# A change to a kernel

A Trainium2 kernel in Tile for eight cores. Each change is traced through the code before it is run; then its result is given, and at the end why.

## The inputs

From the reference program:

~~~python
D_MODEL = 2048
BATCH = 1
SEQ = 256
DEPTH = 2
MLSTM_HEADS = 4
MLSTM_V_DIM = D_MODEL // (2 * MLSTM_HEADS)
MLSTM_QK_DIM = MLSTM_V_DIM // 2
MLSTM_CHUNK = 64
CONV_WIDTH = 4
HEAD_DIM = 64
ATTN_HEADS = D_MODEL // (2 * HEAD_DIM)
KV_HEADS = 4
WINDOW = 128
ATTN_BLOCK = WINDOW
D_FF = 4 * D_MODEL
NORM_EPS = 1e-6
N_MOD = 6
MLSTM_QK_W = MLSTM_HEADS * MLSTM_QK_DIM
MLSTM_V_W = MLSTM_HEADS * MLSTM_V_DIM
ATTN_Q_W = ATTN_HEADS * HEAD_DIM
ATTN_KV_W = KV_HEADS * HEAD_DIM
D_MIX = MLSTM_V_W + ATTN_Q_W
IN_SIZES = (MLSTM_QK_W, MLSTM_QK_W, MLSTM_V_W, MLSTM_V_W, MLSTM_HEADS, MLSTM_HEADS, ATTN_Q_W, ATTN_KV_W, ATTN_KV_W)
D_IN = sum(IN_SIZES)
kernel_name = 'hymba_mlstm_swa_sink_alibi_sandwich_adaln'
_drawn_inputs = setup_float32
def setup_float32(seed: int = 0) -> dict:
    key = jax.random.key(0)
    ks = jax.random.split(key, 24)
    nrm = jax.random.normal
    L = DEPTH
    def gain(k, shape):
        return 1.0 + 0.05 * nrm(k, shape, jnp.float32)
    return {
        'x': nrm(ks[0], (BATCH, SEQ, D_MODEL), jnp.float32),
        'c': nrm(ks[1], (BATCH, D_MODEL), jnp.float32),
        'w_ada': 0.5 * D_MODEL ** -0.5 * nrm(ks[2], (L, D_MODEL, N_MOD * D_MODEL), jnp.float32),
        'b_ada': 0.02 * nrm(ks[3], (L, N_MOD * D_MODEL), jnp.float32),
        'g_pre_mix': gain(ks[4], (L, D_MODEL)),
        'g_post_mix': gain(ks[5], (L, D_MODEL)),
        'g_pre_mlp': gain(ks[6], (L, D_MODEL)),
        'g_post_mlp': gain(ks[7], (L, D_MODEL)),
        'w_in': D_MODEL ** -0.5 * nrm(ks[8], (L, D_MODEL, D_IN), jnp.float32),
        'conv_w': CONV_WIDTH ** -0.5 * nrm(ks[9], (L, CONV_WIDTH, 2 * MLSTM_QK_W), jnp.float32),
        'conv_b': 0.02 * nrm(ks[10], (L, 2 * MLSTM_QK_W), jnp.float32),
        'b_i': 0.1 * nrm(ks[11], (L, MLSTM_HEADS), jnp.float32),
        'b_f': jnp.linspace(3.0, 6.0, MLSTM_HEADS, dtype=jnp.float32)[None, :] + 0.1 * nrm(ks[12], (L, MLSTM_HEADS), jnp.float32),
        'g_mlstm_head': gain(ks[13], (L, MLSTM_HEADS, MLSTM_V_DIM)),
        'g_attn_out': gain(ks[14], (L, ATTN_Q_W)),
        'attn_sinks': 0.5 * nrm(ks[15], (L, ATTN_HEADS), jnp.float32),
        'w_out': D_MIX ** -0.5 * nrm(ks[16], (L, D_MIX, D_MODEL), jnp.float32),
        'w_up': D_MODEL ** -0.5 * nrm(ks[17], (L, D_MODEL, D_FF), jnp.float32),
        'w_down': D_FF ** -0.5 * nrm(ks[18], (L, D_FF, D_MODEL), jnp.float32),
    }
def setup_float32(seed=0):
    import zlib
    import numpy as np
    out = dict(_drawn_inputs(seed))
    spreads = {}
    factors = {'g_post_mlp': 2.854,
     'conv_b': 8.0,
     'b_i': 64.0,
     'g_mlstm_head': 21.615,
     'g_attn_out': 11.638,
     'g_post_mix': 2.751,
     'attn_sinks': 3.57}
    for name, (base, spread) in spreads.items():
        noise = np.random.default_rng([zlib.crc32(name.encode()), seed]).standard_normal(out[name].shape)
        drawn = base * np.exp(spread * noise) if base else spread * noise
        out[name] = jnp.asarray(drawn.astype(out[name].dtype))
    for name, factor in factors.items():
        out[name] = (out[name] * factor).astype(out[name].dtype)
    return out
def setup_inputs():
    return {k: jnp.asarray(v).astype(jnp.bfloat16) for k, v in setup_float32(0).items()}
~~~

## The kernel

This version passes the check below. Parts that the changes do not touch are left out, as marked.

~~~python
import re
import numpy as np
from concourse import mybir
import concourse.bass as bass
BF = mybir.dt.bfloat16
F32 = mybir.dt.float32
ALU = mybir.AluOpType
AF = mybir.ActivationFunctionType
AX = mybir.AxisListType
A8 = ("core_a", "core_b", "hbm")
G8 = [list(range(8))]
NK = 16
EPS = 1e-6
def input_shard_spec():
    return {
        "c": (None, A8),
        "w_ada": (None, A8, None),
        "w_out": (None, None, A8),
        "w_up": (None, None, A8),
        "w_down": (None, A8, None),
        "b_i": (None, ("core_a", "core_b")),
        "b_f": (None, ("core_a", "core_b")),
# ... lines 23 to 50 left out
LIM = 4
SLACK = 0.25
WARM = (2, 0.03)
class _Plan:
    def __init__(self):
        self.ev, self.procs, self.n = {}, [], 0
        self.free, self.eng = {}, {}
        self.t, self.worked, self.last = 0.0, False, None
        self.dma, self.ends = 0.0, []
        self.phases = 0
        self.done = []
        self.lim, self.lat = LIM, 1.0
        self.used = set()
    def op(self, eng, cost):
        if self.last is None:
            dep = 0.0
        elif self.last == eng:
            dep = 0.0 if eng == "PE" else 0.1
        else:
            dep = 0.2 if self.last == "PE" else 0.14
        st = max(self.t + dep, self.eng.get(eng, 0.0))
        self.last = eng
        self.eng[eng] = self.t = st + cost
        self.worked = True
        self.used.add(eng)
    def load(self, us):
        self.dma = max(self.t + 0.7, self.dma) + us
        self.ends.append(self.dma)
        return self.dma + self.lat
    def next_load(self):
        return self.ends[-self.lim] + 1.0 if len(self.ends) >= self.lim else self.t + 0.1
    def send(self, us):
        self.dma = max(self.t + 0.9, self.dma) + us
        return self.dma + 0.6
    def spawn(self, gen, prio=0.0):
        self.procs.append([self.t, prio, self.n, gen, None, False, self.last, None])
        self.n += 1
    def set(self, name, dt=0.0):
        self.ev[name] = self.t + dt
    def phase(self):
        self.phases += 1
        return -1.0 + 0.01 * self.phases
    def at(self, name, t):
        self.ev[name] = t
        print('PLD', name, round(t - 1.0, 2), flush=True)
    def rel(self, tag):
        self.free[tag].append(self.t)
    def run(self):
        while self.procs:
            ready = []
            for p in self.procs:
                t, w = p[0], p[4]
                if w is not None:
                    if w[0] == "+":
                        if not self.free[w[1:]]:
                            continue
                        t = max(t, min(self.free[w[1:]]))
                    elif w not in self.ev:
                        continue
                    else:
                        t = max(t, self.ev[w])
                ready.append((max(t, self.eng.get(p[7], 0.0)), p[1], p[2], t, p))
            assert ready, [p[4] for p in self.procs]
            lo = min(ready)[0]
            _, _, _, t, p = min((r[1], r[0], r[2], r[3], r[4]) for r in ready if r[0] <= lo + SLACK)
            w = p[4]
            if w is not None and w[0] == "+":
                f = self.free[w[1:]]
                f.remove(min(f))
            p[4] = None
            self.cur = p
            self.t, self.worked, self.last = t, False, p[6]
            self.used = set()
            self.nx = None
            try:
                r = next(p[3])
            except StopIteration:
                self.procs.remove(p)
                continue
            p[6] = self.last
            p[5] = self.used == {"PE"} or (p[5] and not self.used)
            p[7] = self.nx or ("PE" if p[5] else None)
            if isinstance(r, str):
                p[0], p[4] = self.t, r
            elif isinstance(r, list):
                p[0] = max(self.t, r[0])
            elif isinstance(r, tuple):
                p[0] = self.t
            else:
                p[0] = self.t + (r if r > 2.0 or not self.worked else 0.0)
class _Eng:
    def __init__(self, plan, eng, kind):
        self._plan, self._eng, self._kind = plan, eng, kind
# ... lines 144 to 178 left out
def kernel(tc, ins, outs):
    ET = mybir.EngineType
    with tc.manual_schedule(engines={ET.PE, ET.Activation, ET.DVE, ET.SP}):
        _body(tc, ins, outs)
def _body(tc, ins, outs):
    nc = tc.nc
    plan = _Plan()
    V, S = _Eng(plan, nc.vector, "DVE"), _Eng(plan, nc.scalar, "ACT")
    PE, GP, SP = _Eng(plan, nc.tensor, "PE"), _Eng(plan, nc.gpsimd, "Pool"), nc.sync
# ... lines 188 to 207 left out
    RING = 22
    plan.free = {"mx": [0.0] * 7, "ring": [0.0] * RING}
    bulk = []
    def load(out, in_):
        i = SP.dma_start(out=out, in_=in_)
        if len(bulk) >= plan.lim:
            tc.add_manual_dep(i.ins, bulk[-plan.lim].ins.name,
                              mybir.DependencyInfo(mybir.DependencyClass.Sync, mybir.DependencyReason.DATA),
                              reason="throttle")
        bulk.append(i)
    xown = [ap_.tile([16, 2048], BF, name=f"xown{h}", tag=f"rmix{h}") for h in range(2)]
    consts = cp.tile([128, 384], F32, name="consts")
    rowsc = cp.tile([2, 128], BF, name="rowsc")
    rows1a = cp.tile([32, 128], BF, name="rows1a")
    rows1b = cp.tile([96, 128], BF, name="rows1b")
    rows2 = cp.tile([20, 128], BF, name="rows2")
    rowsb = [cp.tile([96, 128], BF, name=f"rowsb{l}") for l in range(2)]
    convb = cp.tile([1, 2, 2, 128], BF, name="convb")
    tab = cp.tile([128, 2, 512], BF, name="tab")
    sel = sp.tile([8, 5, 128], F32, name="sel", tag="t5_1")
    F32R = mybir.dt.float32r
    selr = cp.tile([8, 5, 128], F32R, name="selr")
    gb = cp.tile([128, 2, 2], BF, name="gb")
    snk = cp.tile([128, 2, 2], BF, name="snk")
# ... lines 232 to 235 left out
    def grow(t, nm):
        GP.dma_start(out=t, in_=ins[nm].rearrange("l (k p) -> (l k) p", p=128))
    def brow(l):
        GP.dma_start(out=rowsb[l][:], in_=ins["b_ada"][l].rearrange("(k p) -> k p", p=128))
# ... lines 240 to 255 left out
    RATE = 0.36
    def ld(us, *pieces):
        for out, in_ in pieces:
            load(out, in_)
            d = plan.load(us / len(pieces))
            yield [plan.next_load()]
        return d
    def loader():
        yield 1.5
        def ring(shape, name):
            return wp.tile(shape, BF, name=name, tag="ring", bufs=RING)
        def adas(l, i0, i1):
            src = ins["w_ada"][l].rearrange("(k p) c -> p k c", p=128)
            for i in range(2 * i0, 2 * i1):
                yield "+ring"
                t = ring([128, 2, 1024], f"ada{l}_{i}")
                d = yield from ld(1.58, *((t[:, k, :], src[:, k, 1024 * i:1024 * i + 1024]) for k in range(2)))
                ada[(l, i)] = t
                plan.at(f"ada{l}_{i}", d)
        def win(l):
# ... lines 276 to 279 left out
            n = wp.tile([128, 16, 264], BF, name=f"wn{l}", tag="wn")
            g8 = wp.tile([128, 16, 2, 4], BF, name=f"wg{l}", tag="wg")
            def cols(nms):
                for nm in nms:
                    off, idx = {"q": (0, head), "k": (512, head), "a": (3080, pid), "o": (2048, pid)}[nm]
                    t = wp.tile([128, 16, 128], BF, name=f"w{nm}{l}", tag=f"w{nm}")
                    d = yield from ld(2.9, *((t[:, k:k + 4, :], src[:, k:k + 4, bass.ds(idx * 128 + off, 128)])
                                             for k in (0, 4, 8, 12)))
                    r[nm] = t
                    plan.at(f"w{nm}{l}", d)
# ... lines 290 to 299 left out
        def wout(l):
            r = W[("out", l)] = []
            src = ins["w_out"][l].rearrange("(k p) c -> p k c", p=128)
            for k in (1, 0):
                yield "+ring"
                t = ring([128, 8, 256], f"wout{l}_{k}")
                d = yield from ld(1.6, *((t[:, j:j + 4, :], src[:, 8 * k + j:8 * k + j + 4, :]) for j in (0, 4)))
                r.insert(0, t)
                plan.at(f"wout{l}_{k}", d)
        def up(l):
            r = W[("up", l)] = []
            src = ins["w_up"][l].rearrange("(k p) c -> p k c", p=128)
            for i in range(8):
                yield "+ring"
                r.append(ring([128, 2, 1024], f"up{l}_{i}"))
                d = yield from ld(1.6, *((r[-1][:, j, :], src[:, 2 * i + j, :]) for j in range(2)))
                plan.at(f"up{l}_{i}", d)
        def down(l):
            r = W[("down", l)] = []
            src = ins["w_down"][l].rearrange("(k p) c -> p k c", p=128)
            for i in range(8):
                yield "+ring"
                r.append(ring([128, 2048], f"dn{l}_{i}"))
                d = yield from ld(1.6, *((r[-1][:, j:j + 1024], src[:, i, j:j + 1024]) for j in (0, 1024)))
                plan.at(f"dn{l}_{i}", d)
# ... lines 325 to 341 left out
            yield from extra
        def chain(*g):
            for x in g:
                yield from x
        yield from adas(0, 0, 2)
        SP.dma_start(out=tab[:], in_=d_tab[bass.ds(pid, 1)].rearrange("a p b f -> (a p) b f"))
        yield from win(0)
        SP.dma_start(out=sel[:], in_=d_sel[:, :, :])
        plan.lat = -1.5
        yield from adas(0, 2, 4)
        yield from weave(chain(wout(0), up(0)), adas(0, 4, 5), 1)
        yield from down(0)
        yield from adas(0, 5, 6)
        yield from adas(1, 0, 3)
        yield from win(1)
        plan.lim = LIM - 1
        yield from adas(1, 3, 5)
        yield from chain(wout(1), up(1))
        yield from weave(down(1), adas(1, 5, 6), 2)
    ident = consts[:, 0:128]
    triu = consts[:, 128:256]
    mask = consts[:, 256:384]
    identb = cp.tile([128, 128], BF, name="identb")
    onesf = cp.tile([128, 128], F32, name="onesf")
    V.memset(onesf[:], 1.0)
    onesb = cp.tile([128, 128], BF, name="onesb")
    V.memset(onesb[:], 1.0)
    epst = cp.tile([128, 1], F32, name="epst")
    V.memset(epst[:], EPS)
    zcol = cp.tile([128, 1], F32, name="zcol")
    V.memset(zcol[:], 0.0)
    onet = cp.tile([128, 1], F32, name="onet")
    V.memset(onet[:], 1.0)
    raw = cp.tile([128, 2, 260], BF, name="raw")
    kq = cp.tile([128, 2, 256], BF, name="kq")
    vm = cp.tile([128, 2, 128], BF, name="vm")
    vz = cp.tile([128, 2, 2, 192], BF, name="vz")
    kaT = cp.tile([128, 256], BF, name="kaT")
    qz = [cp.tile([128, 2, 128], BF, name=f"qz{h}") for h in range(2)]
    V.memset(raw[:], 0.0)
    V.memset(vz[:], 0.0)
    vf = vz[:].rearrange("p b j c -> p b (j c)")
    for h in range(2):
        V.memset(qz[h][:], 0.0)
    lf = cp.tile([128, 2], F32, name="lf")
    gcl = cp.tile([128, 2], F32, name="gcl")
    Mb = [cp.tile([128, 128], F32, name=f"Mb{h}") for h in range(2)]
    gbf = cp.tile([128, 2, 2], F32, name="gbf")
    nsnk = cp.tile([128, 2, 2], F32, name="nsnk")
    cols2 = cp.tile([128, 20], F32, name="cols2")
    cact = cp.tile([128, 2], BF, name="cact")
    mods = [cp.tile([128, 6, 16], F32, name=f"mod{l}") for l in range(2)]
    bada = [cp.tile([128, 96], F32, name=f"bada{l}") for l in range(2)]
    gcol = cp.tile([128, 4, 2, 16], F32, name="gcol")
    diag = [[cp.tile([128, 4, 128], BF, name=f"dg{l}{j}") for j in range(2)] for l in range(2)]
    prod = [cp.tile([128, 4, 16, 16], BF, name=f"prod{h}") for h in range(2)]
    xT = [cp.tile([128, 16, 16], F32, name=f"xT{h}") for h in range(2)]
    S1a = [cp.tile([128, 16], F32, name=f"S1a{l}") for l in range(2)]
    S1m = [cp.tile([128, 16], F32, name=f"S1m{l}") for l in range(2)]
    Ga = [cp.tile([128, 16], F32, name=f"Ga{l}") for l in range(2)]
    Gm = [cp.tile([128, 16], F32, name=f"Gm{l}") for l in range(2)]
    V.tensor_copy(identb[:], ident)
    def rstd(out, in_, n, tmp):
        S.activation(out=tmp, in_=in_, func=AF.Ln, scale=1.0 / n, bias=epst[0:in_.shape[0], 0:1])
        S.activation(out=out, in_=tmp, func=AF.Exp, scale=-0.5)
    def sigmoid(out, xm, tmp):
        S.activation(out=tmp, in_=xm, func=AF.Exp, scale=-1.0)
        S.activation(out=tmp, in_=tmp, func=AF.Ln, bias=onet[:, 0:1])
        S.activation(out=out, in_=tmp, func=AF.Exp, scale=-1.0)
    def exchange(out, in_, stream, us, **kw):
        with tc.collective(replica_groups=G8, shared_outs=[out], sems=1, stream=stream) as cc:
            inc = cc.remote_dma_broadcast_einops(out, in_, remote_sem=cc.sems[0], **kw)
            cc.wait_inc(cc.sems[0], inc, acquire=[out])
        return [plan.send(us)]
    def pre_c():
        plan.nx = "PE"
        yield 2.5
        plan.nx = "PE"
        yield "+mx"
        p = px.tile([128, 2], BF, name="p2c", tag="mx")
        PE.transpose(p[:], rowsc[:], identb[0:2, 0:2])
        plan.nx = "DVE"
        yield 0.3
        ccol = cp.tile([128, 2], F32, name="ccol")
        V.tensor_copy(ccol[:], p[:])
        plan.rel("mx")
        cs = cp.tile([128, 2], F32, name="cs")
        V.tensor_scalar(out=cs[:], in0=ccol[:], scalar1=-40.0, scalar2=None, op0=ALU.max)
        plan.nx = "ACT"
        yield 0.3
        sigmoid(cs[:], cs[:], cs[:])
        plan.nx = "DVE"
        yield 1.0
        V.tensor_tensor(out=cact[:], in0=ccol[:], in1=cs[:], op=ALU.mult)
        plan.set("cact", 0.2)
    def pre_a():
        plan.nx = "PE"
        yield 7.0
        plan.nx = "PE"
        yield "+mx"
        p = px.tile([128, 32], BF, name="pg0", tag="mx")
        PE.transpose(p[:], rows1a[:], identb[0:32, 0:32])
        plan.nx = "PE"
        yield "+mx"
        p2 = px.tile([128, 96], BF, name="pba0", tag="mx")
        PE.transpose(p2[:], rowsb[0][:], identb[0:96, 0:96])
        plan.nx = "DVE"
        yield 0.3
        V.tensor_copy(gcol[:, 0].rearrange("p b c -> p (b c)"), p[:])
        V.tensor_copy(bada[0][:], p2[:])
        plan.rel("mx")
        plan.rel("mx")
    def pre_s():
        plan.nx = "ACT"
        yield [40.0]
        S.copy(selr[:], sel[:])
    def pre_b():
        plan.nx = "PE"
        yield 17.5
        plan.nx = "PE"
        yield "+mx"
        p = px.tile([128, 20], BF, name="p2", tag="mx")
        PE.transpose(p[:], rows2[:], identb[0:20, 0:20])
        plan.nx = "DVE"
        yield 0.3
        V.tensor_copy(cols2[:], p[:])
        plan.rel("mx")
        V.tensor_copy(gbf[:], gb[:].rearrange("p j l -> p l j"))
        V.tensor_scalar(out=nsnk[:], in0=snk[:], scalar1=-1.0, scalar2=None, op0=ALU.mult)
        plan.set("gbf", 0.1)
        def diags(l):
            for j in range(2):
                for w in range(4):
                    c = 8 * j + 4 * l + w
                    (V if l == 0 else GP).tensor_scalar(
                        out=diag[l][j][:, w, :], in0=identb[:], scalar1=cols2[:, c:c + 1],
                        scalar2=None, op0=ALU.mult)
                plan.nx = "PE"
                yield 0.6
            plan.set(f"diag{l}", 0.1)
        plan.nx = "PE"
        yield 0.5
        yield from diags(0)
        grow(rows1b[0:32, :], "g_post_mix")
        grow(rows1b[32:64, :], "g_pre_mlp")
        grow(rows1b[64:96, :], "g_post_mlp")
        brow(1)
        plan.set("rows1b", 8.0)
        plan.nx = "PE"
        yield "rows1b"
        plan.nx = "PE"
        yield "+mx"
        pt = px.tile([128, 96], BF, name="pg", tag="mx")
        PE.transpose(pt[:], rows1b[:], identb[0:96, 0:96])
        plan.nx = "PE"
        yield "+mx"
        p2 = px.tile([128, 96], BF, name="pba1", tag="mx")
        PE.transpose(p2[:], rowsb[1][:], identb[0:96, 0:96])
        plan.nx = "DVE"
        yield 0.3
        V.tensor_copy(gcol[:, 1:4].rearrange("p a b c -> p (a b c)"), pt[:])
        V.tensor_copy(bada[1][:], p2[:])
        plan.rel("mx")
        plan.rel("mx")
        plan.set("gcol")
        yield [66.0]
        plan.cur[1] = 1.0
        yield from diags(1)
    def der_scale(dst, l, i, g):
        V.scalar_tensor_tensor(out=dst[:], in0=mods[l][:, i, :], scalar=1.0, in1=gcol[:, g, l, :],
                               op0=ALU.add, op1=ALU.mult)
    def der_gate(dst, l, i, g):
        V.tensor_tensor(out=dst[:], in0=mods[l][:, i, :], in1=gcol[:, g, l, :], op=ALU.mult)
    def mod_group(*chunks):
        n = 16 * len(chunks)
        l0, i0 = chunks[0]
        tag = f"{l0}_{i0}"
        pm = None
        for q, (l, i) in enumerate(chunks):
            for half in range(2):
                plan.nx = "PE"
                yield f"ada{l}_{2 * i + half}"
                w = ada[(l, 2 * i + half)]
                if pm is None:
                    plan.nx = "PE"
                    yield "+mx"
                    pm = px.tile([128, 96], F32, name=f"pm{tag}", tag="mx")
                for c in range(8):
                    o = 16 * q + 8 * half + c
                    for k in range(2):
                        mm(pm[:, o:o + 1], lhsT=w[:, k, 128 * c:128 * c + 128], rhs=cact[:, k:k + 1],
                           start=k == 0, stop=k == 1)
                plan.nx = "PE"
                yield (0.42,)
                plan.rel("ring")
        snd = sp.tile([128, 64], F32, name=f"ms{tag}", tag="msnd")
        V.tensor_copy(snd[:, 0:n], pm[:, 0:n])
        plan.rel("mx")
        rcvt = cp.tile([128, 8, 64], F32, name=f"mr{tag}", tag="mr")
        rcv = rcvt[:].rearrange("p r f -> p (r f)")[:, 0:8 * n].rearrange("p (r f) -> p r f", r=8)
        plan.nx = "DVE"
        yield exchange(rcv, snd[:, 0:n], "M", 0.0114 * n, repeat="R p f -> S p R f")
        q = 0
        for l in range(2):
            ii = [i for ll, i in chunks if ll == l]
            if ii:
                a, b = 16 * ii[0], 16 * ii[-1] + 16
                m = mods[l][:].rearrange("p i f -> p (i f)")[:, a:b]
                V.tensor_reduce(out=m, in_=rcv[:, :, q:q + b - a].rearrange("p r f -> p f r"), axis=AX.X, op=ALU.add)
                V.tensor_tensor(out=m, in0=m, in1=bada[l][:, a:b], op=ALU.add)
                q += b - a
        for l, i in chunks:
            if (l, i) == (0, 2) or (l, i) == (1, 0):
                plan.nx = "DVE"
                yield "gcol"
            if i == 1:
                der_scale(S1a[l], l, 1, 0)
            elif i == 2:
                der_gate(Ga[l], l, 2, 1)
            elif i == 4:
                der_scale(S1m[l], l, 4, 2)
            elif i == 5:
                der_gate(Gm[l], l, 5, 3)
            plan.set(f"mod{l}_{i}", 0.2)
    def modproc():
        yield "cact"
        yield from mod_group((0, 0), (0, 1))
        yield from mod_group((0, 2), (0, 3), (0, 4))
        yield from mod_group((0, 5), (1, 0), (1, 1))
        yield from mod_group((1, 2), (1, 3), (1, 4))
        yield from mod_group((1, 5))
    def pre_h(h, out):
        plan.nx = "PE"
        yield 3.0 + 0.8 * h
        plan.nx = "PE"
        yield "+mx"
        po = px.tile([128, 16, 16], BF, name=f"po{h}", tag="mx")
        for k in range(16):
            PE.transpose(po[:, k, :], xown[h][:, 128 * k:128 * k + 128], identb[0:16, 0:16])
        plan.nx = "DVE"
        yield 1.0
        V.tensor_copy(xT[h][:], po[:])
        plan.rel("mx")
        yield 0.5
        yield from prenorm(0, h, S1a[0], mods[0][:, 0, :], "mod0_1", out)
    PN = 1.06
    SUB = (-1.5, -0.5)
    def mixer(l, h, hk, out):
        st = "AB"[h]
        L = f"{l}{h}"
        pt = {}
        T = {}
        plan.cur[1] = plan.phase()
        def tpart(i):
            nm = "qkao"[i]
            plan.nx = "PE"
            yield f"w{nm}{l}"
            w = W[("in", l)][nm]
            if i != 1:
                plan.nx = "PE"
                yield "+mx"
                pt[i] = px.tile([128, 2 if i == 0 else 1, 128], F32, name=f"pt{i}{L}", tag="mx")
            po = pt[0][:, 1, :] if i == 1 else pt[i][:, 0, :]
            for k0 in (0, 8):
                for k in range(k0, k0 + 8):
                    mm(po, lhsT=w[:, k, :], rhs=hk(k), start=k == 0, stop=k == NK - 1)
                plan.nx = "PE"
                yield (PN / 2,)
        def npart(hn):
            plan.nx = "DVE"
            yield f"wn{l}"
            w = W[("in", l)]["n"]
            if not h:
                V.tensor_copy(w[:, :, 256:258].unsqueeze(3), W[("in", l)]["g"][:, :, :, bass.ds(vhead, 1)])
                plan.nx = "PE"
                yield 0.1
            plan.nx = "PE"
            yield "+mx"
            pn = T["pn"] = px.tile([128, 264], F32, name=f"pn{L}", tag="mx")
            for k0 in (0, 8):
                for k in range(k0, k0 + 8):
                    mm(pn[:, 0:258], lhsT=hn(k), rhs=w[:, k, 0:258], start=k == 0, stop=k == NK - 1)
                plan.nx = "PE"
                yield (PN,)
            T["pn_left"] = 2
            plan.spawn(gates(), SUB[h])
            plan.spawn(nat(), SUB[h])
        def used(key):
            T[key] -= 1
            if not T[key]:
                plan.rel("mx")
        def gates():
            pn = T["pn"]
            z = sp.tile([128, 8], F32, name=f"gz{h}")
            plan.nx = "DVE"
            yield 0.3
            plan.nx = "DVE"
            yield "gbf"
            V.tensor_tensor(out=z[:, 0:2], in0=pn[:, 256:258], in1=gbf[:, l, :], op=ALU.add)
            used("pn_left")
            plan.nx = "ACT"
            yield 0.3
            S.activation(out=z[:, 2:3], in_=z[:, 1:2], func=AF.Abs)
            S.activation(out=z[:, 3:4], in_=z[:, 2:3], func=AF.Exp, scale=-1.0)
            S.activation(out=z[:, 4:5], in_=z[:, 3:4], func=AF.Ln, bias=onet[:, 0:1])
            plan.nx = "DVE"
            yield 1.0
            V.scalar_tensor_tensor(out=lf[:, h:h + 1], in0=z[:, 1:2], scalar=0.0, in1=z[:, 4:5],
                                   op0=ALU.min, op1=ALU.subtract)
            lfb = sp.tile([128, 2, 128], F32, name=f"lfb{h}")
            V.tensor_copy(lfb[:, 0, :], lf[:, h:h + 1].to_broadcast([128, 128]))
            if h:
                V.tensor_copy(lfb[:, 1, :], lf[:, 0:1].to_broadcast([128, 128]))
            plan.nx = "PE"
            yield 0.4
            plan.nx = "PE"
            yield "+mx"
            pg = px.tile([128, 3, 128], F32, name=f"pgt{L}", tag="mx")
            mm(pg[:, 0, 0:1], lhsT=triu, rhs=lf[:, h:h + 1], start=True, stop=h == 0)
            if h:
                mm(pg[:, 0, 0:1], lhsT=onesf[:], rhs=lf[:, 0:1], start=False, stop=True)
            mm(pg[:, 1, :], lhsT=lfb[:, 0, :], rhs=triu, start=True, stop=h == 0)
            if h:
                mm(pg[:, 1, :], lhsT=lfb[:, 1, :], rhs=onesf[:], start=False, stop=True)
            plan.nx = "DVE"
            yield 0.5
            V.tensor_tensor(out=gcl[:, h:h + 1], in0=z[:, 0:1], in1=pg[:, 0, 0:1], op=ALU.subtract)
            gbc = sp.tile([128, 128], F32, name=f"gbc{h}")
            V.tensor_copy(gbc[:], gcl[:, h:h + 1].to_broadcast([128, 128]))
            plan.nx = "PE"
            yield 0.5
            mm(pg[:, 2, :], lhsT=gbc[:], rhs=ident, start=True, stop=True)
            plan.nx = "DVE"
            yield 0.5
            V.tensor_tensor_scan(out=Mb[h][:], data0=pg[:, 2, :], data1=zcol[:].to_broadcast([128, 128]),
                                 initial=0.0 if h == 0 else Mb[0][:, 127:128], op0=ALU.max, op1=ALU.max)
            E = T["E"] = sp.tile([128, 2, 128], F32, name=f"E{h}", tag=f"u{h}")
            dd = sp.tile([128, 128], F32, name=f"dd{h}", tag=f"dd{h}")
            V.scalar_tensor_tensor(out=dd[:], in0=Mb[h][:], scalar=gcl[:, h:h + 1], in1=mask,
                                   op0=ALU.subtract, op1=ALU.max)
            em = T["em"] = sp.tile([128, 128], F32, name=f"em{h}")
            V.tensor_tensor(out=em[:], in0=pg[:, 1, :], in1=Mb[h][:], op=ALU.add)
            plan.rel("mx")
# ... lines 685 to 689 left out
            S.activation(out=em[:], in_=em[:], func=AF.Exp, scale=-1.0)
            plan.set(f"E{L}", 0.7)
        def nat():
            pn = T["pn"]
            plan.nx = "DVE"
            yield 0.3
            kan = sp.tile([128, 2, 64], BF, name=f"kan{h}")
# ... lines 697 to 702 left out
            pk = px.tile([128, 128], BF, name=f"pk{L}", tag="mx")
# ... lines 704 to 709 left out
            plan.rel("mx")
            plan.set(f"kaT{L}", 0.3)
        def conv():
            plan.nx = "ACT"
# ... lines 714 to 722 left out
            pc = px.tile([128, 2, 128], F32, name=f"pc{L}", tag="mx")
# ... lines 724 to 730 left out
            xm = sp.tile([128, 2, 128], F32, name=f"xm{h}")
# ... lines 732 to 743 left out
            pS = px.tile([128, 2, 128], F32, name=f"pS{L}", tag="mx")
# ... lines 745 to 752 left out
            Pt = sp.tile([128, 2, 128], BF, name=f"Ptm{h}")
# ... lines 754 to 760 left out
            pnd = px.tile([128, 2, 128], F32, name=f"pnd{L}", tag="mx")
# ... lines 762 to 767 left out
            dn = sp.tile([128, 128], F32, name=f"dn{h}", tag=f"dd{h}")
# ... lines 769 to 772 left out
            rc = sp.tile([128, 128], F32, name=f"rc{h}")
# ... lines 774 to 779 left out
            hr = T["hr"] = sp.tile([128, 128], F32, name=f"hr{h}")
# ... lines 781 to 784 left out
            S.activation(out=T["sq"][:, 0, :], in_=hr[:], func=AF.Square)
            plan.set(f"hr{L}", 0.3)
        def attn():
            plan.nx = "ACT"
# ... lines 789 to 800 left out
            ps = px.tile([128, 2, 256], F32, name=f"ps{L}", tag="mx")
# ... lines 802 to 808 left out
            mx = sp.tile([128, 8, 2], F32, name=f"mxs{h}")
            V.tensor_reduce(out=mx[:, 0, :], in_=ps[:, :, 0:nk], axis=AX.X, op=ALU.max)
            V.scalar_tensor_tensor(out=mx[:, 2, :], in0=mx[:, 0, :], scalar=-1.0, in1=nsnk[:, l, :],
                                   op0=ALU.mult, op1=ALU.min)
            V.tensor_tensor(out=mx[:, 3, :], in0=mx[:, 2, :], in1=nsnk[:, l, :], op=ALU.subtract)
            plan.nx = "ACT"
            yield 1.5
            pr = sp.tile([128, 2, 256], BF, name=f"pr{h}")
            for j in range(2):
                S.activation(out=pr[:, j, 0:nk], in_=ps[:, j, 0:nk], func=AF.Exp, bias=mx[:, 2, j:j + 1],
                             accum_out=mx[:, 4, j:j + 1])
            plan.rel("mx")
            S.activation(out=mx[:, 5, :], in_=mx[:, 3, :], func=AF.Exp)
            plan.nx = "DVE"
            yield 1.0
            V.tensor_tensor(out=mx[:, 6, :], in0=mx[:, 4, :], in1=mx[:, 5, :], op=ALU.add)
            V.reciprocal(out=mx[:, 7, :], in_=mx[:, 6, :])
            for j in range(2):
                V.tensor_scalar(out=pr[:, j, 0:nk], in0=pr[:, j, 0:nk], scalar1=mx[:, 7, j:j + 1],
                                scalar2=None, op0=ALU.mult)
            plan.nx = "PE"
            yield 0.7
            plan.nx = "PE"
            yield "+mx"
            pp = px.tile([128, 2, 2, 128], BF, name=f"pp{L}", tag="mx")
            for j in range(2):
                for b in range(h + 1):
                    PE.transpose(pp[:, j, b, :], pr[:, j, 128 * b:128 * b + 128], identb[:])
            plan.nx = "ACT"
            yield 0.4
            prT = sp.tile([128, 2, 2, 128], BF, name=f"prT{h}")
            S.copy(prT[:, :, 0:h + 1, :], pp[:, :, 0:h + 1, :])
            plan.rel("mx")
            plan.nx = "PE"
            yield 0.6
            plan.nx = "PE"
            yield "+mx"
            pa = px.tile([128, 128], F32, name=f"pa{L}", tag="mx")
            n = 0
            for j in range(2):
                for b in range(h + 1):
                    mm(pa[:], lhsT=vf[:, b, 128 * j:128 * j + 128], rhs=prT[:, j, b, :], start=n == 0, stop=n == 2 * h + 1)
                    n += 1
            plan.nx = "ACT"
            yield 0.4
            S.activation(out=T["sq"][:, 1, :], in_=pa[:], func=AF.Square)
            S.activation(out=T["mix"][:, 1, :], in_=pa[:], func=AF.Copy, scale=cols2[:, 18 + l:19 + l])
            plan.rel("mx")
            plan.set(f"att{L}", 0.4)
        def ogate():
            plan.nx = "DVE"
            yield 0.1
            og = T["og"] = sp.tile([128, 128], F32, name=f"og{h}")
            V.tensor_scalar(out=og[:], in0=pt[3][:, 0, :], scalar1=-40.0, scalar2=None, op0=ALU.max)
            plan.rel("mx")
            plan.nx = "ACT"
            yield 1.0
            sigmoid(og[:], og[:], og[:])
            plan.set(f"og{L}", 0.9)
        T["sq"] = sp.tile([128, 2, 128], BF, name=f"sqm{h}")
        T["mix"] = sp.tile([128, 2, 128], BF, name=f"mix{h}")
        t_h = plan.t
        hc = ap_.tile([128, 16, 128], BF, name=f"hc{h}", tag=f"bufx{h}")
        for f, k0, k1 in ((V.tensor_copy, 0, 5), (S.copy, 5, 11), (GP.tensor_copy, 11, 16)):
            f(hc[:, k0:k1, :].rearrange("p k (r t) -> p k r t", r=8),
              hk.full[:, :, k0:k1, :].rearrange("p r k t -> p k r t"))
            plan.t, plan.last = t_h, None
        def hn(k):
            return hc[:, k, :]
        plan.nx = "DVE"
        yield 0.9
        yield from npart(hn)
        yield from tpart(0)
        yield from tpart(1)
        plan.spawn(conv(), SUB[h])
        yield from tpart(2)
        plan.spawn(attn(), SUB[h])
        yield from tpart(3)
        if h and l == 0:
            plan.set("m1done")
        plan.spawn(ogate(), SUB[h])
        plan.cur[1] = -1.6 + 0.1 * h
        plan.nx = "DVE"
        yield f"hr{L}"
        plan.nx = "DVE"
        yield f"og{L}"
        mix, sq = T["mix"], T["sq"]
        V.scalar_tensor_tensor(out=mix[:, 0, :], in0=T["hr"][:], scalar=cols2[:, 16 + l:17 + l],
                               in1=T["og"][:], op0=ALU.mult, op1=ALU.mult)
        plan.nx = "PE"
        yield f"att{L}"
        plan.nx = "PE"
        yield "+mx"
        pst = px.tile([1, 256], F32, name=f"pst{L}", tag="mx")
        mm(pst[:], lhsT=onesb[:, 0:1], rhs=sq[:].rearrange("p a b -> p (a b)"), start=True, stop=True)
        plan.nx = "ACT"
        yield 0.3
        sst = sp.tile([1, 256], F32R, name=f"sst{h}")
        S.copy(sst[:], pst[:])
        plan.rel("mx")
        rst = cp.tile([8, 256], F32R, name=f"rst{L}", tag=f"rst{h}")
        rmix = ap_.tile([128, 8, 2, 128], BF, name=f"rmix{L}", tag=f"rmix{h}")
        rv = rmix[:].rearrange("p r a b -> p r (a b)")
        with tc.collective(replica_groups=G8, shared_outs=[rst[:], rv], sems=2, stream=st + "m") as cc:
            i0 = cc.remote_dma_broadcast_einops(rst[:], sst[:], remote_sem=cc.sems[0],
                                                repeat="R p f -> S (R p) f")
            i1 = cc.remote_dma_broadcast_einops(rv, mix[:].rearrange("p a b -> p (a b)"),
                                                remote_sem=cc.sems[1], repeat="R p f -> S p R f")
            cc.wait_inc(cc.sems[0], i0, acquire=[rst[:]])
            cc.wait_inc(cc.sems[1], i1, acquire=[rv])
        t_rst = plan.send(0.03)
        t_rmix = plan.send(1.46)
        plan.nx = "PE"
        yield [t_rst]
        plan.nx = "PE"
        yield "+mx"
        pr4 = px.tile([128, 4, 128], F32, name=f"pr4{L}", tag="mx")
        plan.nx = "PE"
        yield "+mx"
        pr1 = px.tile([128, 128], F32, name=f"pr1{L}", tag="mx")
        mm(pr1[:], lhsT=selr[:, 4, :], rhs=rst[:, 128:256], start=True, stop=True)
        for m in range(4):
            mm(pr4[:, m, :], lhsT=selr[:, m, :], rhs=rst[:, 0:128], start=True, stop=True)
        plan.nx = "ACT"
        yield 0.6
        rs = sp.tile([128, 5, 128], F32, name=f"rsm{h}", tag=f"t5_{h}")
        rsb = sp.tile([128, 5, 128], BF, name=f"rsb{h}")
        S.activation(out=rs[:, 4, :], in_=pr1[:], func=AF.Ln, bias=epst[:, 0:1])
        S.activation(out=rsb[:, 4, :], in_=rs[:, 4, :], func=AF.Exp, scale=-0.5)
        S.activation(out=rs[:, 0:4, :], in_=pr4[:], func=AF.Ln, bias=epst[:, 0:1])
        S.activation(out=rsb[:, 0:4, :], in_=rs[:, 0:4, :], func=AF.Exp, scale=-0.5)
        plan.rel("mx")
        plan.rel("mx")
        plan.nx = "DVE"
        yield [t_rmix]
        V.tensor_tensor(out=rmix[:, :, 1, :], in0=rmix[:, :, 1, :],
                        in1=rsb[:, 4:5, :].to_broadcast([128, 8, 128]), op=ALU.mult)
        mv = rmix[:].rearrange("p (m j) a t -> p m j a t", m=4)[:, :, :, 0, :]
        V.tensor_tensor(out=mv, in0=mv, in1=rsb[:, 0:4, :].unsqueeze(2).to_broadcast([128, 4, 2, 128]),
                        op=ALU.mult)
        plan.nx = "PE"
        yield 0.8
        w = W[("out", l)]
        po = []
        for c in range(2):
            plan.nx = "PE"
            yield "+mx"
            po.append(px.tile([128, 128], F32, name=f"pwo{c}{L}", tag="mx"))
        for a in (1, 0):
            plan.nx = "PE"
            yield f"wout{l}_{a}"
            if a == 0:
                plan.nx = "PE"
                yield 0.1
            for c in range(2):
                for R in range(8):
                    mm(po[c][:], lhsT=w[a][:, R, 128 * c:128 * c + 128],
                       rhs=rmix[:, R, a, :], start=a == 1 and R == 0, stop=a == 0 and R == 7)
                plan.nx = "PE"
                yield (0.5,)
        freed(("out", l), 2)
        ys = sp.tile([128, 8, 2, 16], BF, name=f"ys{h}")
        for c in range(2):
            (V.tensor_copy if c else S.copy)(ys[:, :, c, :], po[c][:].rearrange("p (s t) -> p s t", s=8))
            plan.rel("mx")
        yr = cp.tile([128, 8, 32], BF, name=f"yr{L}", tag=f"yr{h}")
        yield exchange(yr[:], ys[:].rearrange("p s c t -> p s (c t)"), st + "y", 0.19, rearrange="R p S f -> S p R f")
        out.append(yr[:].rearrange("p r f -> p (r f)"))
    users = {}
    def freed(key, n):
        users[key] = users.get(key, 0) + 1
        if users[key] == 2:
            for _ in range(n):
                plan.rel("ring")
    def bk(t):
        return t.unsqueeze(2).to_broadcast([128, 16, 16])
    def bt(t):
        return t.unsqueeze(1).to_broadcast([128, 16, 16])
    def sums(h, n):
        plan.nx = "PE"
        yield "+mx"
        ps = px.tile([128, n, 16], F32, name=f"pq{n}", tag="mx")
        for k in range(16):
            mm(ps[:], lhsT=onesb[:], rhs=prod[h][:, 4 - n:4, k, :], start=k == 0, stop=k == 15)
        plan.nx = "ACT"
        yield 0.5
        return ps
    def send_h(l, h, xs, rs2, sh, out):
        V.tensor_tensor(out=xs, in0=xs, in1=bt(rs2), op=ALU.mult)
        hb = sp.tile([128, 16, 16], BF, name=f"hb{h}")
        V.tensor_tensor(out=hb[:], in0=xs, in1=bk(sh), op=ALU.add)
        rh = ap_.tile([128, 8, 256], BF, name=f"rh{l}{h}", tag=f"bufh{h}")
        yield exchange(rh[:], hb[:].rearrange("p k t -> p (k t)"), "AB"[h], 1.46, repeat="R p f -> S p R f")
        v = rh[:].rearrange("p r (k t) -> p r k t", k=16)
        def f(k):
            return v[:, :, k, :]
        f.full = v
        out.append(f)
    def post(l, h, y, G, S1, sh, gev, hev, out, psum=False):
        y3 = y.rearrange("p (k t) -> p k t", k=16)
        S.activation(out=prod[h][:, 0 if S1 is not None else 3], in_=y3, func=AF.Square)
        plan.nx = "DVE"
        yield gev
        u = sp.tile([128, 16, 16], F32, name=f"u{h}", tag=f"u{h}")
        V.tensor_tensor(out=u[:], in0=y3, in1=bk(G[:]), op=ALU.mult)
        if psum:
            plan.rel("mx")
        if S1 is not None:
            V.tensor_tensor(out=prod[h][:, 1], in0=u[:], in1=xT[h][:], op=ALU.mult)
            S.activation(out=prod[h][:, 2], in_=u[:], func=AF.Square)
        plan.nx = "PE"
        yield 0.1
        n = 1 if S1 is None else 4
        ps = yield from sums(h, n)
        r = sp.tile([128, 6, 16], F32, name=f"rr{h}")
        rstd(r[:, 1, :], ps[:, 0, :], 2048.0, r[:, 0, :])
        plan.nx = "DVE"
        yield 0.1
        rs = r[:, 1, :]
        if S1 is not None:
            V.tensor_tensor(out=r[:, 2, :], in0=rs, in1=ps[:, 2, :], op=ALU.mult)
            V.scalar_tensor_tensor(out=r[:, 2, :], in0=ps[:, 1, :], scalar=2.0, in1=r[:, 2, :],
                                   op0=ALU.mult, op1=ALU.add)
            V.tensor_tensor(out=r[:, 2, :], in0=r[:, 2, :], in1=rs, op=ALU.mult)
            V.tensor_tensor(out=r[:, 3, :], in0=r[:, 2, :], in1=ps[:, 3, :], op=ALU.add)
            plan.nx = "ACT"
            yield 0.1
            rstd(r[:, 5, :], r[:, 3, :], 2048.0, r[:, 4, :])
        plan.rel("mx")
# ... lines 1038 to 1041 left out
        plan.nx = "DVE"
# ... lines 1043 to 1046 left out
    def prenorm(l, h, S1, sh, hev, out):
        S.activation(out=prod[h][:, 3], in_=xT[h][:], func=AF.Square)
        plan.nx = "PE"
        yield 0.1
        ps = yield from sums(h, 1)
        r = sp.tile([128, 6, 16], F32, name=f"rr{h}")
        rstd(r[:, 5, :], ps[:, 0, :], 2048.0, r[:, 4, :])
        plan.rel("mx")
        plan.nx = "DVE"
        yield hev
        u = sp.tile([128, 16, 16], F32, name=f"u{h}", tag=f"u{h}")
        V.tensor_tensor(out=u[:], in0=xT[h][:], in1=bk(S1[:]), op=ALU.mult)
        yield from send_h(l, h, u[:], r[:, 5, :], sh, out)
    def relu2(l, h, g, pu, uT):
        rl = sp.tile([128, 4, 128], F32, name=f"rl{h}", tag=f"t5_{h}")
        for q in range(2):
            V.tensor_scalar(out=rl[:, 2 * q:2 * q + 2], in0=pu[:, 2 * q:2 * q + 2], scalar1=0.0, scalar2=None,
                            op0=ALU.max)
        plan.rel("mx")
        plan.nx = "ACT"
        yield 0.01
        plan.t -= 0.34
        for q in range(2):
            S.activation(out=uT[:, 4 * g + 2 * q:4 * g + 2 * q + 2, :], in_=rl[:, 2 * q:2 * q + 2], func=AF.Square)
        plan.set(f"uT{l}{h}{g}", 0.14)
    def evac(l, h, g, pd, ys):
        (V.tensor_copy if g % 2 else S.copy)(
            ys[:, :, 4 * g:4 * g + 4, :].rearrange("p s c t -> p c s t"),
            pd[:].rearrange("p c (s t) -> p c s t", s=8))
        plan.rel("mx")
        plan.set(f"yd{l}{h}{g}")
        yield 0.1
    def mlp(l, h, hk, out):
        st = "AB"[h]
        plan.cur[1] = plan.phase()
        plan.nx = "PE"
        yield f"up{l}_0"
        up, dn = W[("up", l)], None
        uT = ap_.tile([128, 8, 128], BF, name=f"uT{l}{h}", tag=f"uT{h}")
        for g in range(2):
            plan.nx = "PE"
            yield "+mx"
            pu = px.tile([128, 4, 128], F32, name=f"pu{l}{h}{g}", tag="mx")
            for f in range(4):
                ff = 4 * g + f
                for k in range(NK):
                    if ff == 0 and k % 2 == 0:
                        plan.nx = "PE"
                        yield f"up{l}_{k // 2}"
                    mm(pu[:, f, :], lhsT=up[k // 2][:, k % 2, 128 * ff:128 * ff + 128], rhs=hk(k),
                       start=k == 0, stop=k == NK - 1)
                    if k % 8 == 7:
                        plan.nx = "PE"
                        yield (PN / 2,)
            plan.spawn(relu2(l, h, g, pu, uT), plan.cur[1] - 0.5)
        freed(("up", l), 8)
        plan.nx = "PE"
        yield f"dn{l}_0"
        dn = W[("down", l)]
        ys = ap_.tile([128, 8, 16, 16], BF, name=f"yd{l}{h}", tag=f"rmix{h}")
        for g in range(4):
            plan.nx = "PE"
            yield "+mx"
            pd = px.tile([128, 4, 128], F32, name=f"pd{l}{h}{g}", tag="mx")
            for f in range(4):
                dt = 4 * g + f
                for k in range(8):
                    if dt == 0:
                        plan.nx = "PE"
                        yield f"dn{l}_{k}"
                        if k % 4 == 0:
                            plan.nx = "PE"
                            yield f"uT{l}{h}{k // 4}"
                    mm(pd[:, f, :], lhsT=dn[k][:, 128 * dt:128 * dt + 128], rhs=uT[:, k, :],
                       start=k == 0, stop=k == 7)
                plan.nx = "PE"
                yield (PN / 2,)
            plan.spawn(evac(l, h, g, pd, ys), plan.cur[1] - 0.5)
        freed(("down", l), 8)
        for g in range(4):
            plan.nx = "PE"
            yield f"yd{l}{h}{g}"
        yr = ap_.tile([128, 8, 256], BF, name=f"ydr{l}{h}", tag=f"bufx{h}")
        plan.nx = "PE"
        yield exchange(yr[:], ys[:].rearrange("p s c t -> p s (c t)"), st + "d", 1.46, rearrange="R p S f -> S p R f")
        plan.cur[1] = -1.6 + 0.1 * h
        plan.nx = "PE"
        yield "+mx"
        py = px.tile([128, 256], F32, name=f"py{l}{h}", tag="mx")
        for R in range(8):
            mm(py[:], lhsT=identb[:], rhs=yr[:, R, :], start=R == 0, stop=R == 7)
        yield 1.1
        out.append(py[:])
    def half(h):
        hk = []
        yield from pre_h(h, hk)
        for l in range(2):
            y, y2 = [], []
            yield from mixer(l, h, hk[-1], y)
            yield from post(l, h, y[0], Ga[l], S1m[l], mods[l][:, 3, :], f"mod{l}_2", f"mod{l}_4", hk)
            yield from mlp(l, h, hk[-1], y2)
            if l == 0:
                yield from post(l, h, y2[0], Gm[0], S1a[1], mods[1][:, 0, :], "mod0_5", "mod1_1", hk, True)
            else:
                yield from post(l, h, y2[0], Gm[1], None, None, "mod1_5", None, None, True)
        xb = sp.tile([128, 16, 16], BF, name=f"xb{h}")
        V.tensor_copy(xb[:], xT[h][:])
        plan.nx = "PE"
        yield 0.4
        of = ap_.tile([16, 2048], BF, name=f"of{h}", tag=f"bufh{h}")
        for q in range(2):
            plan.nx = "PE"
            yield "+mx"
            pf = px.tile([16, 8, 128], BF, name=f"pf{h}{q}", tag="mx")
            for k in range(8):
                PE.transpose(pf[:, k, :], xb[:, 8 * q + k, :], identb[:])
            plan.nx = "DVE"
            yield 0.6
            (V.tensor_copy if q else S.copy)(of[:, 1024 * q:1024 * q + 1024], pf[:].rearrange("p k t -> p (k t)"))
            plan.rel("mx")
        og_ = ap_.tile([128, 2048], BF, name=f"og{h}", tag=f"bufx{h}")
        yield exchange(og_[:], of[:], "AB"[h], 1.46, repeat="R p f -> S (R p) f")
        SP.dma_start(out=outs[0][0, 128 * h:128 * h + 128, :], in_=og_[:])
        plan.done.append(h)
    def keep_warm():
        junk = pz.tile([128, 128], F32, name="junk")
        yield 3.0
        while len(plan.done) < 2:
            for _ in range(WARM[0]):
                mm(junk[:], lhsT=identb[:], rhs=identb[:], start=True, stop=True)
            yield (0.0,)
            yield WARM[1]
    plan.spawn(keep_warm(), 5.0)
    plan.spawn(loader(), -3.0)
    plan.spawn(pre_c())
    plan.spawn(pre_a())
    plan.spawn(modproc(), -2.0)
    plan.spawn(half(0), -1.0)
    plan.spawn(half(1), 0.0)
    plan.spawn(pre_b(), -4.5)
    plan.spawn(pre_s(), 1.0)
    plan.run()
    es.close()
~~~

## The check

Each version is built for the chip and then run in the instruction-level simulator with its race detector on. The run must end, and the outputs must be finite and agree with the reference within bounds. A version can fail by a data race, a semaphore race, a deadlock, NaN or inf, wrong values, a read of memory that it has not written, or a refusal by the build. The simulator fills memory that was never written with NaN and refuses most reads of bytes that still belong to an earlier tile. Tile gives a tile its slot at its first write; tiles of one tag take their slots in the order in which the code first writes them, while other ready work may be reordered; a deadlock over slots is found when the kernel is built.

## Change 1, to the kernel above

~~~diff
--- before.py
+++ after.py
@@ -453,8 +453,9 @@
         plan.rel("mx")
     def pre_s():
         plan.nx = "ACT"
-        yield [40.0]
+        yield [36.0]
         S.copy(selr[:], sel[:])
+        plan.set("selr", 0.2)
     def pre_b():
         plan.nx = "PE"
         yield 17.5
@@ -566,7 +567,10 @@
     def modproc():
         yield "cact"
         yield from mod_group((0, 0), (0, 1))
+        p = plan.cur[1]
+        plan.cur[1] = -0.3
         yield from mod_group((0, 2), (0, 3), (0, 4))
+        plan.cur[1] = p
         yield from mod_group((0, 5), (1, 0), (1, 1))
         yield from mod_group((1, 2), (1, 3), (1, 4))
         yield from mod_group((1, 5))
@@ -920,6 +924,7 @@
         t_rmix = plan.send(1.46)
         plan.nx = "PE"
         yield [t_rst]
+        yield "selr"
         plan.nx = "PE"
         yield "+mx"
         pr4 = px.tile([128, 4, 128], F32, name=f"pr4{L}", tag="mx")
@@ -1184,6 +1189,6 @@
     plan.spawn(half(0), -1.0)
     plan.spawn(half(1), 0.0)
     plan.spawn(pre_b(), -4.5)
-    plan.spawn(pre_s(), 1.0)
+    plan.spawn(pre_s(), -0.2)
     plan.run()
     es.close()
~~~

### Trace

1. Hunks in order.
   - `pre_s`: planner time 40.0 becomes 36.0, and `plan.set("selr", 0.2)` follows the copy. Touches `sel` (tag `t5_1`) and `selr`.
   - `modproc`: entry priority -2.0 becomes -0.3 for `(0, 2), (0, 3), (0, 4)`, then is restored. Touches order on PE, DVE and ACT, tag `mx`, the `ring` releases, `msnd`, `mr` and stream "M".
   - `mixer`: `yield "selr"` after `yield [t_rst]`, before the `mx` requests of `pr4` and `pr1`.
   - Spawn: `pre_s` priority 1.0 becomes -0.2.
   - No shape, operand or space changes.

2. Is `sel` written before the copy that now comes at 36? The write is `SP.dma_start(out=sel[:], ...)`, issued after `adas(0, 0, 2)` and `win(0)`. The first loads four ring tiles at 1.58, 6.3 in all. `cols` costs 2.9 for each of q, k, a and o, 11.6 in all. The cost of `wn` and `wg` stands in left-out lines; at the same rate 264 columns come to about 6. From a start of 1.5 + 0.7 the total is near 26, and `next_load` returns `ends[-4] + 1.0`, which is earlier than the last end. The `sel` DMA is therefore issued about 10 before 36. Ring use by then is 4 of 22, so no slot wait delays it. The estimate rests partly on unseen lines, but the margin is wide. The actual landing of the DMA is covered by the dependency tracked from `sel`'s write to the copy, not by planner time.

3. Can ACT, held at the copy, block `sel`'s own DMA? SP's earlier instructions wait on the throttle, `bulk[-plan.lim]`, which is an earlier load; first uses of ring slots need no release. There is no cycle.

4. Does another `t5_1` tile take `sel`'s slot before the copy? The users are `rsm1` and `rl1`. `rsm1` is first written after half 1 passes `yield "selr"`, and `plan.set` follows the copy in program order; `rl1` comes later still, in the mlp. The old code relied on time 40 alone; the new event closes this, and closes the first read `lhsT=selr[:, 4, :]` too.

5. Does the event wait stall the planner? `run` skips an entry while `w not in self.ev`. `pre_s` needs only its time and ACT, holds no `mx`, and always sets the name. At the wait the mixer has released `pst` through `plan.rel("mx")` and has not asked for `pr4`. Later mixers (layer 1) find the name already set, with a past time. `yield` of a string sets `p[0] = self.t`, which keeps `t_rst`. Priority -0.2 can postpone the copy within 0.25, but other entries' times rise past it, so it is chosen.

6. Does `plan.cur[1]` name the right entry? `self.cur = p` is set just before `next`, and both assignments run inside `modproc`'s own `next`: the first after the first group's final `plan.set`, the second after the second group's. The local `p` holds -2.0, so it is restored properly.

7. Can the second group starve into a cycle? At -0.3 the mixers (-0.99, -0.98, then -1.6 and -1.5) win PE ties. Each half then reaches `post`, which waits for `mod0_2` and later `mod0_4`. At that wait the half holds no `mx` bank: `y` lies in `yr`, and `pwo` was released. The group needs one of seven banks, so PE comes free for it.

8. Does the loader depend on the group circularly? Ring tiles through `adas(0, 4, 5)` number 4 + 4 + 2 + 8 + 2 = 20, within 22. So all six tiles of the group load without its releases. `down(0)` reaches 28: 22 plus the first group's 4 gives 26, so its last two wait for the group's releases (or `wout`'s). The mlp needing them comes after `post`, hence after the group. Acyclic. Slots come from a free pool, and the planner counts a release only after the readers are written.

9. Are values read before they exist? `Ga[0]`, `S1m[0]` and `mods[0][:, 3, :]` are written before the `plan.set` of `mod0_2` and `mod0_4`; `post` waits on both. `bada[0]` comes from `pre_a` near 7, and the group waits on `gcol`. `mr` and `msnd` are still used by one sequential process. The schedule does not depend on `pid`, so all cores write collectives in one order.

10. PSUM: `pm` is one 96-column tile in its own bank; its matmuls run one column at a time, `start=k == 0` then `stop=k == 1`. Delay changes none of that, and Tile orders the evacuation.

11. No fault is found. The riskiest access is the earlier read of `sel` at 36, closed by its DMA being written after `win(0)`, about 10 earlier; the read of `selr` is closed by `yield "selr"`. The remaining doubt is the left-out load costs and slot behaviour under the new order. The forecast is a pass.

Verdict before the run: it passes the check (chance of passing: 86 in 100).

### Result

The version passed the check.

## Why change 1 passed

A near version read memory that it had not written, or went out of bounds:

~~~text
concourse.bass_interp.WorkerFailure: Worker process crashed during simulation: 1 (exit code 1), 3 (exit code 1), 4 (exit code 1), 5 (exit code 1), 6 (exit code 1), 7 (exit code 1)
Worker 1 raised RuntimeError: Attempt to read data for sbuf tensor selr_133 (id: 18) accessed memory that's uninitialized
(The other workers' errors are in this exception's `raised`, and on stderr.)
~~~

From that version to this one:

~~~diff
--- before.py
+++ after.py
@@ -454,6 +454,7 @@
     def pre_s():
         plan.nx = "ACT"
-        yield [40.0]
+        yield [36.0]
         S.copy(selr[:], sel[:])
+        plan.set("selr", 0.2)
     def pre_b():
         plan.nx = "PE"
@@ -924,4 +925,5 @@
         plan.nx = "PE"
         yield [t_rst]
+        yield "selr"
         plan.nx = "PE"
         yield "+mx"
@@ -1188,5 +1190,5 @@
     plan.spawn(half(1), 0.0)
     plan.spawn(pre_b(), -4.5)
-    plan.spawn(pre_s(), 1.0)
+    plan.spawn(pre_s(), -0.2)
     plan.run()
     es.close()
~~~

The weak place is `selr`. It is written once, by `S.copy(selr[:], sel[:])` in `pre_s`, and first read in the mixer by `mm(pr1[:], lhsT=selr[:, 4, :], ...)`. These are separate generators, and the planner decides which is written into the program first. Tile's dependencies follow that written order, so a read written before the copy gets no edge to it.

The starting kernel had only planner time to keep the copy first: `yield [40.0]`. The near version already contains the `modproc` hunk, since the two do not differ there, but keeps `yield [40.0]`, spawn priority 1.0 and no event. With the second modulation group at -0.3, the mixers win PE ties. A read of `selr` was then written before the copy, because the copy is its only write and Tile would hold any read written after it. The message fits: `selr_133` "accessed memory that's uninitialized", in six workers. It names the tensor but not the reading instruction; the `pr1` matmul is the likely one.

This version adds `plan.set("selr", 0.2)` after the copy and `yield "selr"` before the `pr4` and `pr1` requests. `run` skips an entry whose name is not in `self.ev`, so the read is always written after the copy. The time 36.0 and priority -0.2 only bring the copy earlier. The event is what guarantees order. This rule comes from the code, and the message confirms its lack; event alone at 40.0: not run.

On a chip. No chip run of this version is shown, and a pass in the simulator leaves that open.

The trace in hindsight. The forecast was right. Step 4 decided it: "The old code relied on time 40 alone; the new event closes this", with step 5 showing that the wait always ends. Step 11 names `sel` at 36 as the riskiest access, while the near run failed on `selr`, which the same step closes.

The recounts hold: 20 ring tiles through `adas(0, 4, 5)`, 28 with `down(0)`, six for the group.

Steps 2 and 3 lean on left-out loader lines; step 7 on left-out `mx` releases in `conv` and `attn`; step 9 on the left-out wait for `mod0_4` in `post`. The pass settles the doubts about load costs and slots for this schedule in the simulator.

To carry over. When a change shifts priorities in a planner that fixes program order, check each buffer passed between generators for an event set after its write and awaited before its first read. A planned time alone does not order them.
